# A change to a kernel

A Trainium2 kernel in raw Bass. Each change is traced through the code before it is run; then its result is given, and at the end why.

## The inputs

From the reference program:

~~~python
D_MODEL = 1024
BATCH = 1
SEQ = 256
DEPTH = 2
CONV_WIDTH = 512
CONV_GROUPS = 8
CONV_K = 3
MLA_HEADS = 8
MLA_Q_LORA = 256
MLA_KV_LORA = 128
MLA_NOPE = 64
MLA_ROPE = 32
MLA_V = 64
MLA_QK = MLA_NOPE + MLA_ROPE
ROPE_THETA = 10000.0
DIL_PATTERNS = ((128, 1), (512, 4), (2048, 16))
DIL_GROUPS = len(DIL_PATTERNS)
DIL_HEADS = 8
DIL_HEAD_DIM = 64
DIL_WIDTH = DIL_HEADS * DIL_HEAD_DIM
N_BRANCH = 3
Q_BLOCK = 128
EPS = 1e-6
SPLIT_SIZES = ((CONV_WIDTH,) * 4
               + (MLA_Q_LORA, MLA_KV_LORA, MLA_ROPE, MLA_HEADS * MLA_V)
               + (DIL_GROUPS * DIL_WIDTH,) * 3 + (DIL_WIDTH,)
               + (N_BRANCH * D_MODEL,))
SPLIT_POINTS = tuple(int(v) for v in np.cumsum(SPLIT_SIZES)[:-1])
N_IN = int(sum(SPLIT_SIZES))
DEPTH_2 = 1
CTX_LEN = 256
GRID_W = 64
HEAD_DIM = 64
GQA_HEADS = 8
GQA_KV_HEADS = 2
GQA_GROUP = GQA_HEADS // GQA_KV_HEADS
DIFF_HEADS = 4
DIFF_V_DIM = 2 * HEAD_DIM
MIX_WIDTH = GQA_HEADS * HEAD_DIM + DIFF_HEADS * DIFF_V_DIM
def setup_inputs(seed=0):
    out = dict(first_inputs(seed))
    for name, value in second_inputs(seed + 1).items():
        if name != "x":
            out[name + "_2"] = value
    return out
def setup_inputs(seed=0):
    import zlib
    import numpy as np
    out = dict(_drawn_inputs(seed))
    spreads = {}
    factors = {'conv_b': 3.55,
     'q_a_norm_g': 8.0,
     'kv_a_norm_g': 8.0,
     'mla_q_norm_g': 7.841,
     'mla_k_norm_g': 7.309,
     'dil_q_norm_g': 8.0,
     'dil_k_norm_g': 6.934,
     'g_attn_2': 4.295,
     'gqa_q_norm_2': 8.0,
     'gqa_k_norm_2': 8.0,
     'diff_subln_2': 22.935,
     'b_router_2': 42.808,
     'b_in_2': 52.11,
     'b_out_2': 64.0,
     'g_ffn_2': 7.562}
    for name, (base, spread) in spreads.items():
        noise = np.random.default_rng([zlib.crc32(name.encode()), seed]).standard_normal(out[name].shape)
        drawn = base * np.exp(spread * noise) if base else spread * noise
        out[name] = jnp.asarray(drawn.astype(out[name].dtype))
    for name, factor in factors.items():
        out[name] = (out[name] * factor).astype(out[name].dtype)
    return out
~~~

## The kernel

This version passes the check below. Parts that the changes do not touch are left out, as marked.

~~~python
from contextlib import ExitStack
import concourse.bass as bass
from concourse import mybir
F32 = mybir.dt.float32
F32R = mybir.dt.float32r
I32 = mybir.dt.int32
ALU = mybir.AluOpType
ACT = mybir.ActivationFunctionType
AX = mybir.AxisListType
P = 128
T = 256
TT = T // P
D = 1024
DC = D // P
LAYERS = 2
EPS = 1e-6
W = 512
HALF = 64
MQK, MROPE, MHEADS = 96, 32, 8
GROUPS, DHEADS = 3, 8
NEXP = 32
TOPK = 4
SLOTS = 64
MAXJOBS = 16
MASKED = -1.0e30
LRING = 2
PARTS = 3
RING = 4
MRING = 6
TILE = 8 * W
COL_AB, COL_AC, COL_AX, COL_AZ, COL_LORA = 0, 512, 1024, 1536, 2048
COL_BZ, COL_DQ, COL_DK, COL_DV, COL_CZ, COL_GATE = 2464, 2976, 4512, 6048, 7584, 8096
N_IN = 11168
LORA = 416
N_QKV = 2304
ADAS = 4
ADA_AFTER = {1: 1, 3: 2, 5: 3, 7: 4, 9: 5, 10: 6, 11: 7}
ADA_LOAD = {2: 1, 4: 2, 6: 3, 8: 4, 10: 5, 12: 6, 13: 7}
UNITS = [("ada", None, (0,))]
HEAD = len(UNITS)
LATENT = [("mq", None, (h, t)) for h in range(2) for t in range(TT)]
LATENT += [("mkv", None, (h, t)) for h in range(2) for t in range(TT)]
LONG = [("lora", ())] + [(kind, (g,)) for kind in ("dq", "dk", "dv") for g in range(GROUPS)]
# ... lines 44 to 50 left out
PREP = len(UNITS)
# ... lines 52 to 57 left out
FILL = len(UNITS)
UNITS += [("merge", 22 + b, (p, b)) for b in range(3) for p in range(4)]
MERGED = len(UNITS)
UNITS += [("out", 25 + n, (n, p)) for n in range(2) for p in range(2)]
NU = len(UNITS)
NT = 28
SPLIT = [(x[1], u) for u, x in enumerate(UNITS) if x[0] in ("lora", "dq", "dk", "dv", "z", "ac", "ax", "ab",
                                                            "az", "gate", "out") and x[2][-1] == 0
         or x[0] == "merge" and x[2][0] == 0]
NQ = 4 * len(SPLIT)
QUARTER = {u: 4 * i for i, (_, u) in enumerate(SPLIT)}
NQ_PREP, NQ_FILL, NQ_MERGED = QUARTER[PREP], QUARTER[FILL], QUARTER[MERGED]
assert NQ % PARTS == 0
NUSED = 3 * (NQ - NQ_MERGED + NQ_FILL) // 4
BANKS = 4
SHORT = [u for u, x in enumerate(UNITS) if x[0] in ("ada", "mq", "mkv")]
BANK = [BANKS + (SHORT.index(u) + 1) % 2 if u in SHORT else (u - sum(v < u for v in SHORT)) % BANKS for u in range(NU)]
PER_BANK = (NU - len(SHORT)) // BANKS
assert (NU - len(SHORT)) % BANKS == 0 and len(SHORT) % 2 == 0 and NT % LRING == 0
NORMED = [u for u, x in enumerate(UNITS) if x[0] in ("lora", "dq", "mq", "mkv", "dk")]
NN = len(NORMED)
MEANS = [[u] if UNITS[u][0] in ("mq", "mkv") else [u, u + 1] for u in NORMED
         if UNITS[u][0] in ("mq", "mkv") or UNITS[u][2][-1] == 0]
MEAN_OF = {u: i for i, us in enumerate(MEANS) for u in us}
NG = len(MEANS)
ZUNITS = [u for u, x in enumerate(UNITS) if x[0] in ("z", "az")]
TURN = {}
LONG_AT = [u for u in range(PREP) if u in QUARTER]
# ... lines 86 to 91 left out
QN = 6
JOBS = [("mla", h) for h in range(0, MHEADS, 2)]
JOBS += [("dil", h, t) for h in range(0, DHEADS, 2) for t in range(TT)]
NJ = len(JOBS)
NMLA = MHEADS // 2
ROUNDS = []
# ... lines 98 to 100 left out
NR = sum(map(len, ROUNDS))
FIRST_ROUND = [sum(map(len, ROUNDS[:j])) for j in range(NJ + 1)]
STEPS = [[(0, 1), (2,)] if job[0] == "dil" and job[2] == 1 else [(0, 1, 2)] for job in JOBS]
FIRST_STEP = [sum(map(len, STEPS[:j])) for j in range(NJ + 1)]
QUARTERS = [3, 4] + [3] * (NJ - 1)
assert sum(QUARTERS) == NQ_FILL - NQ_PREP
assert all(QUARTERS[j + 1] >= len(ROUNDS[j]) for j in range(NJ))
DONE_IN = [[PREP + u for u in range(FILL - PREP)
            if sum(QUARTERS[:s]) < 4 * (u // 2) + 4 <= sum(QUARTERS[:s + 1])] for s in range(NJ + 1)]
assert PREP + 2 in DONE_IN[2] and PREP + 6 in DONE_IN[4] and PREP + 8 in DONE_IN[6]
NM = NJ + 1
NTR = NN + NR
NS = FIRST_STEP[NJ] + 1
BUNITS = [("qa", 0, (t,)) for t in range(TT)]
BUNITS += [("ka", 1, (t,)) for t in (2, 3, 0, 1)]
BFIRST = len(BUNITS)
# ... lines 117 to 119 left out
BADA = len(BUNITS)
BUNITS += [("ada", 5 + n, (n,)) for n in range(4)]
BQKV = len(BUNITS)
BUNITS += [("out2", 9 + n, (n, p)) for n in range(2) for p in range(2)]
NBU = len(BUNITS)
LAG = 2
BTURNED = [u for u, x in enumerate(BUNITS) if x[0] in ("qa", "ka", "qb", "kb")]
BNORMED = [u for u, x in enumerate(BUNITS) if x[0] in ("qa", "ka")]
AHEADS, DIFFS = 8, 4
BJOBS = [("gqa", h, t) for h in range(0, AHEADS, 2) for t in range(TT)]
NGQA = len(BJOBS)
BJOBS += [("diff", h, t) for h in range(DIFFS) for t in range(TT)]
NBJ = len(BJOBS)
BROUNDS = [[[(w, c) for c in (2 * r, 2 * r + 1) for w in range(2)] for r in range(2)] if job[0] == "gqa" else
           [[(0, c) for c in range(4)]] for job in BJOBS]
BFIRST_ROUND = [sum(map(len, BROUNDS[:j])) for j in range(NBJ + 1)]
BHALVES = [4] + [2] * NGQA + [1] * (NBJ - NGQA)
assert all(BHALVES[j + 1] >= len(BROUNDS[j]) for j in range(NBJ))
assert sum(BHALVES) == 2 * (BQKV - BFIRST)
BDONE_IN = [[BFIRST + u for u in range(BQKV - BFIRST) if sum(BHALVES[:s]) < 2 * u + 2 <= sum(BHALVES[:s + 1])]
            for s in range(NBJ + 1)]
BFLIPS = [("turn", u) for u in range(BFIRST)]
# ... lines 142 to 144 left out
LAMBDA_INIT = 0.8 - 0.6 * 1.0
GLU_LIMIT = 7.0
GLU_ALPHA = 1.702
PAIRS = NEXP // 2
PARKED, NPARK = PAIRS, 2
assert PARKED % 2 == 0
LAYER_PARAMS = dict(norm_g=DC, b_gate=3 * DC, conv_w=12, conv_b=4, q_a=2, kv_a=1, dil_q=3, dil_k=3,
                    mla_q=MQK, mla_k=MQK)
BLOCK_PARAMS = dict(b_ada=48, g_attn=DC, g_ffn=DC, g_final=DC, subln=1, gqa_q=HALF,
                    gqa_k=HALF, lam=4 * HALF, b_router=NEXP, w_router=DC * NEXP)
CONSTS = dict(ident=P, cosm=2 * 32, sinm=2 * 32, mask=384, dist=GROUPS * 384, iota=2 * P,
              cosx=2 * 64, sinx=2 * 64, before=P, pick=2, expert=3 * NEXP, start=3 * NEXP, job=MAXJOBS)
def places(widths):
    at, out = 0, {}
    for name, n in widths.items():
        out[name] = (at, n)
        at += n
    return out, at
LP, NLP = places(LAYER_PARAMS)
BP, NBP = places(BLOCK_PARAMS)
CP, NCP = places(CONSTS)
CHAINED = dict(layer=111, pair=2, job=2)
def slope(g, h):
    return 2.0 ** (-8.0 * (g * DHEADS + h + 1) / (GROUPS * DHEADS))
def build(nc, c_in, xT, ctxT, consts, layer_params, block_params, w_in, w_uq, w_ukv, w_out_a, w_out_b, w_out_c,
          w_o, w_ada, w_qkv, w_o2, e_in, eb_in, e_out, eb_out, out, sizes=None, debug=None):
    PER = sizes or CHAINED
    with ExitStack() as ctx:
        def sb(name, shape, dt=F32):
            return ctx.enter_context(nc.sbuf_tensor(name, shape, dt))
        def sem(name):
            return ctx.enter_context(nc.semaphore(name))
        with ExitStack() as before_block:
            def early(name, shape, dt):
                return before_block.enter_context(nc.sbuf_tensor(name, shape, dt))
# ... lines 180 to 193 left out
        with nc.sbuf_tensor("h_hi", [P, DC, T], F32R) as h_hi:
            pass
        with nc.sbuf_tensor("parked_tiles", [P, NPARK, TILE], F32) as park:
            pass
        h = sb("h", [P, DC, T])
        LATENT_AT = 3 * 16 + 2 * 16 + 3 * 768 + 2 * W + TT * MROPE + 24 * T + TT * 3 * W
        with ExitStack() as before_space:
            before_space.enter_context(nc.sbuf_tensor("before_latent", [P, LATENT_AT], F32))
            latent_r = before_space.enter_context(nc.sbuf_tensor("latent_r", [P, 2 * MHEADS, T], F32R))
        space = sb("space", [P, 20888])
# ... lines 204 to 214 left out
        def take(*shape):
            n = 1
            for s in shape:
                n *= s
            v = space[:, top[0]:top[0] + n]
            top[0] += n
            if len(shape) == 2:
                return v.rearrange("p (a b) -> p a b", b=shape[1])
            if len(shape) == 3:
                return v.rearrange("p (a b c) -> p a b c", b=shape[1], c=shape[2])
            return v
# ... lines 226 to 288 left out
        onehot = take(2, SLOTS)
        sel = take(TT, P)
        selg = take(TT, 2 * P)
# ... lines 292 to 306 left out
        gate_half = take(TT, NEXP)
        gateT = take(T)
        pos = take(TT, 40)
# ... lines 310 to 320 left out
        def c_(name):
            a, n = CP[name]
            return cst[:, a:a + n]
        def l_(name, i=0, n=None):
            a, m = LP[name]
            a += layer_now[0] * NLP
            return par[:, a + i:a + i + (n or m)]
        def b_(name, i=0, n=None):
            a, m = BP[name]
            return bpar[:, a + i:a + i + (n or m)]
        ident = c_("ident")
        bank = [ctx.enter_context(nc.psum_tensor(f"bank{i}", [P, W], F32)) for i in range(BANKS)]
        score = ctx.enter_context(nc.psum_tensor("score", [P, 2 * W], F32))
        flip = ctx.enter_context(nc.psum_tensor("flip", [P, W], F32))
        mixed = ctx.enter_context(nc.psum_tensor("mixed", [P, W], F32))
# ... lines 336 to 376 left out
        bpar_loaded = sem("bpar_loaded")
# ... lines 378 to 402 left out
        table_ready = sem("table_ready")
# ... lines 404 to 413 left out
        onehot_ready = sem("onehot_ready")
        selg_ready = sem("selg_ready")
# ... lines 416 to 428 left out
        def bank_of(u):
            return bank[BANK[u]] if BANK[u] < BANKS else (mixed, score[:, W:2 * W])[BANK[u] - BANKS]
        def free_of(u):
            return bank_free[BANK[u]]
        def freed(l, u):
            return l * sum(b == BANK[u] for b in BANK) + sum(b == BANK[u] for b in BANK[:u]) + 2
        def done(l, u):
            return (l + 1) * NU + u + 1
        def split_count(l, k):
            return (l + 1) * NQ + k + 1
        def used_count(l, k):
            return (l + 1) * NUSED + 3 * ((k if k < NQ_FILL else k - NQ_MERGED + NQ_FILL) // 4) + k % 4 + 1
        def raw_part(k):
            tl, u = SPLIT[k // 4]
            if UNITS[u][0] == "merge":
                return ring[:, tl % LRING, :].rearrange("p (c n) -> p c n", c=4)[:, :, (k % 4) * T:(k % 4 + 1) * T]
            n = LORA if k < 4 else W
            return ring[:, tl % LRING, :].rearrange("p (c n) -> p c n", c=DC)[:, 2 * (k % 4):2 * (k % 4) + 2, 0:n]
        def split_part(w, k):
            if UNITS[SPLIT[k // 4][1]][0] == "merge":
                return w[:, k % PARTS, :, :].rearrange("p a (b n) -> p (a b) n", b=2)
            return w[:, k % PARTS, :, 0:LORA if k < 4 else W]
        def probs_of(j):
            n = 768 if len(STEPS[j]) == 2 else 384
            a = 0 if JOBS[j][0] == "dil" and n == 384 or JOBS[j][0] == "mla" and JOBS[j][1] % 4 == 0 else 768
            return pair_probs[:, a:a + 2 * n].rearrange("p (w n) -> p w n", w=2)
        def first_flip(j):
            return NN + FIRST_ROUND[j]
        def bdone(u):
            return (LAYERS + 1) * NU + u + 1
        def bfreed(u):
            return LAYERS * PER_BANK + u // BANKS + 2
        SCORE0, FLIP0, MIXED0 = LAYERS * NS, LAYERS * NTR, LAYERS * NM
        S_JOBS, S_SUB = 2, 2 + NBJ
        S_FFN, S_FINAL = S_SUB + 1, S_SUB + 2
        F_TOK = len(BFLIPS)
        F_MOE = F_TOK + 4
        M_ADA, M_LOGITS, M_POS, M_GATE = NBJ, 1 + NBJ, 2 + NBJ, 3 + NBJ
        M_END = M_GATE + 1
        def score_left(s):
            return SCORE0 + s + 1
        def job_flip(j, r):
            return FLIP0 + BFLIPS.index(("job", j, r))
        def block_sync(sp):
            sp.wait_ge(mixed_free, MIXED0 + 1)
            sp.dma_start(bpar, block_params).then_inc(bpar_loaded, 16)
            sp.dma_start(ctx_x, ctxT).then_inc(bpar_loaded, 16)
            sources = [(w_qkv, 0, W), (w_qkv, W, 256), (w_qkv, 768, W), (w_qkv, 1280, W), (w_qkv, 1792, W)]
            sources += [(w_ada, (LAYERS * 4 + n) * W, W) for n in range(4)]
# ... lines 478 to 489 left out
            def expert_tile(we, wo, j):
                if j < 4:
                    src = we.rearrange("(p j r) n -> p j (r n)", p=P, j=4)[:, j, :]
                else:
                    src = wo.rearrange("(b p a) n -> p b (a n)", p=P, b=2)[:, j - 4, :]
                sp.dma_start(ring[:, j, :], src).then_inc(mlanded[j], 16)
            def expert(e, m, first=0):
                we = e_in[bass.ds(e, 1)].rearrange("a k n -> (a k) n")
                wo = e_out[bass.ds(e, 1)].rearrange("a k n -> (a k) n")
                for j in range(first, MRING):
                    if j == 3:
                        sp.wait_ge(lin_done, m)
                    elif j == 5:
                        sp.wait_ge(eout_done, m)
                    else:
                        sp.wait_ge(mused, m * 4 + (0, 1, 2, 3, 3)[j] + 1)
                    sp.sem_inc(asked, 1)
                    expert_tile(we, wo, j)
# ... lines 508 to 514 left out
            sp.wait_ge(mix_ready, 1)
            sp.dma_start(bout[0:NEXP, :], eb_out).then_inc(bpar_loaded, 16)
            def park_tile(j):
                sp.dma_start(park[:, j, :], e_in[PARKED].rearrange("(p j r) n -> p j (r n)", p=P, j=4)[:, j, :]
                             ).then_inc(parked, 16)
            sp.wait_ge(unit_done, bdone(NBU - 1))
            park_tile(1)
            sp.wait_ge(table_ready, 1)
            sp.dma_start(bin_sb[0:NEXP, :], eb_in).then_inc(bpar_loaded, 16)
            sp.wait_ge(flipped, FLIP0 + F_TOK + 4)
            park_tile(0)
# ... lines 526 to 540 left out
        def ada_rows(pe, b, w8, parts):
            for k in parts:
                for g in range(4):
                    c = 4 * k + g
                    ins = pe.matmul(b[32 * g:32 * g + 32, :], silu[:, c, :], w8[:, c, :], start=k == 0, stop=k == 1,
                                    tile_position=(0, 32 * g))
            return ins
        def pick(pe, rows_, at):
            for m in range(4):
                ins = pe.matmul(mixed[:, at + 2 * m:at + 2 * m + 2], rows_[:, m * P:(m + 1) * P], c_("pick"),
                                start=True, stop=True)
            return ins
        def block_tensor(pe):
            pe.sem_inc(mused, 4)
            def start(u):
                tl = BUNITS[u][1]
                before = LAYERS * 16 * NT // LRING if tl % RING < LRING else 0
                pe.wait_ge(landed[tl % RING], before + 16 * (tl // RING + 1))
                pe.wait_ge(bank_free[u % BANKS], bfreed(u) - 1)
            def place(u):
                return bank[u % BANKS], ring[:, BUNITS[u][1] % RING, :].rearrange("p (c n) -> p c n", c=DC)
# ... lines 562 to 587 left out
            def turn(u):
                r = BTURNED.index(u)
                pe.wait_ge(bqn_ready, r + 1)
                pe.wait_ge(flip_free, FLIP0 + BFLIPS.index(("turn", u)) + 1)
                for i in range(2 if BUNITS[u][0] == "ka" else 4):
                    ins = pe.transpose(flip[:, i * P:(i + 1) * P], bqn[:, r % 2, i * P:(i + 1) * P], ident)
                ins.then_inc(flipped, 1)
            for u in range(BFIRST + LAG):
# ... lines 596 to 602 left out
            def bfill():
                u, part = BFIRST + bhalves[0] // 2, bhalves[0] % 2
                bhalves[0] += 1
                project(u, (part,))
            def scores(j):
                kind, hd, t = BJOBS[j]
                pe.wait_ge(score_free, score_left(S_JOBS + j))
                cols = slice(t * P, (t + 1) * P)
                for w in range(2):
                    rows = slice(HALF * w, HALF * w + HALF)
                    if kind == "gqa":
                        q, k = qaT[rows, hd // 2, cols], kaT[rows, hd // 4, :]
                    else:
                        q, k = qbT[rows, hd, cols], kbT[rows, hd, :]
                    ins = pe.matmul(score[:, W * w:W * w + W], q, k, start=True, stop=True)
                ins.then_inc(scored, 1)
            def values(j):
# ... lines 620 to 622 left out
                for r, blocks in enumerate(BROUNDS[j]):
                    pe.wait_ge(flip_free, job_flip(j, r) + 1)
                    for i, (w, c) in enumerate(blocks):
                        ins = pe.transpose(flip[:, i * P:(i + 1) * P], probs[:, j % 2, w * W + c * P:w * W + (c + 1) * P],
                                           ident)
                    ins.then_inc(flipped, 1)
                    bfill()
# ... lines 630 to 695 left out
            for t in range(TT):
                ins = pe.matmul(mixed[:, T + t * NEXP:T + (t + 1) * NEXP], gateT[0:NEXP, t * P:(t + 1) * P],
                                ident[0:NEXP, 0:NEXP], start=True, stop=True)
            ins.then_inc(logits_done, 1)
            for r in range(4):
                t, q = r // 2, r % 2
                pe.wait_ge(flip_free, FLIP0 + F_TOK + r + 1)
                for i in range(4):
                    ins = pe.transpose(flip[:, i * P:(i + 1) * P], h[:, 4 * q + i, t * P:(t + 1) * P], ident)
                ins.then_inc(flipped, 1)
            pe.wait_ge(chosen_ready, 1)
            pe.wait_ge(mixed_free, MIXED0 + M_POS + 1)
            pe.matmul(mixed[:, 0:32], c_("before"), chosen[:, 0, :], start=True, stop=True)
            pe.matmul(mixed[:, 32:64], c_("before"), chosen[:, 1, :], start=True, stop=False)
            pe.matmul(mixed[:, 32:64], ones, chosen[:, 0, :], start=False, stop=True)
            pe.matmul(mixed[:, 64:96], ones, chosen[:, 0, :], start=True, stop=False)
            pe.matmul(mixed[:, 64:96], ones, chosen[:, 1, :], start=False, stop=True).then_inc(mixed_done, 1)
            pe.wait_ge(gate_in, 2)
            pe.wait_ge(mixed_free, MIXED0 + M_GATE + 1)
            for t in range(TT):
                ins = pe.matmul(mixed[0:NEXP, t * P:(t + 1) * P], gate[:, t, :], ident, start=True, stop=True)
            ins.then_inc(mixed_done, 1)
            def bias_out():
                pe.wait_ge(mixed_free, MIXED0 + M_END + 1)
                pe.wait_ge(bpar_loaded, 64)
                for b in range(BANKS):
                    pe.wait_ge(bank_free[b], bfreed(NBU - BANKS + b))
                for c in range(DC):
                    pe.matmul(bank[c // 2][:, (c % 2) * T:(c % 2 + 1) * T], bout[0:NEXP, c * P:(c + 1) * P],
                              gateT[0:NEXP, :], start=c % 2 == 0, stop=False, skip_group_check=True)
            def gather(q, dst):
                for i in range(4):
                    for t in range(TT):
                        ins = pe.matmul(dst[:, i * P:(i + 1) * P], hTM[:, t, (4 * q + i) * P:(4 * q + i + 1) * P],
                                        sel[:, t, :], start=t == 0, stop=t == TT - 1)
                ins.then_inc(gathered_half, 1)
            glu_bank, lin_bank = score[:, 0:W], score[:, W:2 * W]
            def expert_in(m, hh, biased, here=False, behind=False):
                def product(j, r, which):
                    tile_ = park[:, j, :] if here and j < NPARK else ring[:, j, :]
                    wk = tile_[:, (2 * r + which) * D:(2 * r + which + 1) * D]
                    for blk in range(2):
                        ins = pe.matmul(score[HALF * blk:HALF * blk + HALF, which * W:(which + 1) * W],
                                        xs[:, 2 * j + r, HALF * hh:HALF * hh + HALF], wk[:, blk * W:(blk + 1) * W],
                                        start=j == 0 and r == 0, stop=j == 3 and r == 1)
                    return ins
                pe.wait_ge(glu_free, m + 1)
                pe.wait_ge(lin_free, m + 1)
                for j in range(3):
# ... lines 745 to 752 left out
                    if j == 1:
                        pe.wait_ge(onehot_ready, biased)
                        for which in range(2):
                            for blk in range(2):
                                at = which * D + blk * W
                                pe.matmul(score[HALF * blk:HALF * blk + HALF, which * W:(which + 1) * W],
                                          onehot[:, hh, :], bin_sb[:, at:at + W], start=False, stop=False)
                pe.wait_ge(mlanded[3], m * 16 + 16)
                for which in range(2):
                    for r in range(2):
                        ins = product(3, r, which)
                    ins.then_inc((glu_done, lin_done)[which], 1)
            def expert_out(m, hh):
                pe.wait_ge(act_in, m + 2)
                pe.wait_ge(eout_free, m + 1)
                for half in range(2):
                    pe.wait_ge(mlanded[4 + half], m * 16 + 16)
                    for a in range(4):
                        for side in range(2):
                            blk = side if hh == 0 else 1 - side
                            ins = pe.matmul(mixed[HALF * side:HALF * side + HALF, :],
                                            actT[:, hh, a * P + HALF * half:a * P + HALF * half + HALF],
                                            ring[:, 4 + half, a * D + blk * W:a * D + (blk + 1) * W],
                                            start=half == 0 and a == 0, stop=half == 1 and a == 3)
                    ins.then_inc((mused, eout_done)[half], 1)
            def turn_act(m, hh):
                pe.wait_ge(act_ready, m + 1)
                for a in range(4):
                    ins = pe.transpose(glu_bank[:, a * P:(a + 1) * P], lin[:, hh, a::4], ident)
                ins.then_inc(act_turned, 1)
            def turn_sel(n):
                pe.wait_ge(selg_ready, n)
                for half in range(2):
                    for t in range(TT):
                        ins = pe.transpose(flip[:, half * T + t * P:half * T + (t + 1) * P],
                                           selg[:, t, half * P:(half + 1) * P], ident)
                ins.then_inc(sel_turned, 1)
            def scatter(chunks):
                for c in chunks:
                    ins = pe.matmul(bank[c // 2][:, (c % 2) * T:(c % 2 + 1) * T],
                                    ys[:, c // 4, (c % 4) * P:(c % 4 + 1) * P], spread[:, c // 4, :], start=False,
                                    stop=False, skip_group_check=True)
                return ins
# ... lines 796 to 800 left out
            gather(1, lin_bank)
            def two_experts(i, first=False, here=False, behind=False):
                pe.wait_ge(rows_in, i * 2 + 2)
                pe.wait_ge(act_in, i * 2 + 1)
                expert_in(i * 2, 0, i + 1, here, behind)
                pe.wait_ge(eout_free, i * 2 + 1)
                if first:
                    bias_out()
                else:
                    pe.wait_ge(spread_in, i + 1)
                    scatter(range(0, 6))
                turn_act(i * 2, 0)
                if not first:
                    scatter(range(6, DC))
                turn_sel(i + 1)
                expert_out(i * 2, 0)
                expert_in(i * 2 + 1, 1, i + 1, behind=here or behind)
                pe.wait_ge(spread_in, i + 2)
                pe.wait_ge(sel_ready, i + 2)
                gather(0, flip)
                turn_act(i * 2 + 1, 1)
                pe.wait_ge(lin_free, i * 2 + 3)
                gather(1, lin_bank)
                expert_out(i * 2 + 1, 1)
            two_experts(0, first=True)
            with pe.Fori(1, PARKED // 2) as i:
                two_experts(i)
            two_experts(PARKED // 2, here=True)
            with pe.Fori(PARKED // 2 + 1, PAIRS) as i:
                two_experts(i, behind=True)
            pe.wait_ge(eout_free, NEXP + 1)
            scatter(range(DC)).then_inc(scattered, 1)
            n_jobs = pe.value_load(jobi[0:1, MAXJOBS:MAXJOBS + 1], min_val=0, max_val=MAXJOBS)
            with pe.If(n_jobs > 0):
                with pe.Fori(0, n_jobs) as i:
                    pe.wait_ge(rows_in, i * 2 + 2 * PAIRS + 2)
                    pe.wait_ge(sel_ready, i + PAIRS + 2)
                    gather(0, flip)
                    gather(1, lin_bank)
                    pe.wait_ge(rows_in, i * 2 + 2 * PAIRS + 4)
                    turn_sel(i + PAIRS + 1)
                    expert_in(i + NEXP, 0, i + PAIRS + 1, behind=True)
                    turn_act(i + NEXP, 0)
                    expert_out(i + NEXP, 0)
                    pe.wait_ge(spread_in, i + PAIRS + 2)
                    pe.wait_ge(eout_free, i + NEXP + 2)
                    scatter(range(DC)).then_inc(scattered, 1)
# ... lines 848 to 852 left out
        def block_scalar(act):
            act.wait_ge(bpar_loaded, 32)
            act.wait_ge(scored, SCORE0 + 1)
            act.activation(hc, ctx_x, ACT.Square).then_inc(bsquared, 1)
            act.wait_ge(lam_in, 1)
            act.activation(lam[:, 2:4], lam[:, 0:2], ACT.Exp).then_inc(lam_exp, 1)
            def stream_root(n, s):
                act.wait_ge(bvar, n)
                act.activation(brsx, bvarx, ACT.Sqrt).then_inc(broot, 1)
# ... lines 862 to 881 left out
            def unturn(u):
                kind, _, who = BUNITS[u]
                t = who[0]
                act.wait_ge(flipped, FLIP0 + BFLIPS.index(("turn", u)) + 1)
                v = flip[:, :].rearrange("p (a t) -> p a t", t=P)
                n = 2 if kind == "ka" else 4
                dst = dict(qa=qaT, ka=kaT, qb=qbT, kb=kbT)[kind][:, 0:n, t * P:(t + 1) * P]
                act.activation(dst, v[:, 0:n, :], ACT.Copy,
                               scale=HALF ** -0.5 if kind in ("qa", "qb") else 1.0).then_inc(flip_free, 1)
# ... lines 891 to 934 left out
            def gathered(n, q):
                act.wait_ge(gathered_half, n)
                src = (flip[:, :], score[:, W:2 * W])[q]
                act.activation(xs[:, 4 * q:4 * q + 4, :], src.rearrange("p (a t) -> p a t", t=P),
                               ACT.Copy).then_inc(rows_in, 1)
            def sel_spread(n):
                act.wait_ge(sel_turned, n)
                act.activation(spread.rearrange("p a t -> p (a t)"), flip[:, :], ACT.Copy).then_inc(spread_in, 1)
            def tanh(m, hh):
                act.wait_ge(glu_free, m + 2)
                act.activation(tanh_g[:, hh, :], glu[:, hh, :], ACT.Tanh, scale=GLU_ALPHA / 2).then_inc(glu_tanh, 1)
            def turned_in(m, hh):
                act.wait_ge(act_turned, m + 1)
                act.activation(actT[:, hh, :], score[:, 0:W], ACT.Copy).then_inc(act_in, 1)
            act.sem_inc(act_in, 1)
            act.sem_inc(spread_in, 1)
            gathered(1, 0)
            gathered(2, 1)
            with act.Fori(0, PAIRS) as i:
                tanh(i * 2, 0)
                turned_in(i * 2, 0)
# ... lines 956 to 960 left out
            n_jobs = act.value_load(jobi[0:1, MAXJOBS:MAXJOBS + 1], min_val=0, max_val=MAXJOBS)
            with act.If(n_jobs > 0):
                with act.Fori(0, n_jobs) as i:
                    gathered(i * 2 + 2 * PAIRS + 3, 0)
                    gathered(i * 2 + 2 * PAIRS + 4, 1)
                    sel_spread(i + PAIRS + 1)
                    tanh(i + NEXP, 0)
                    turned_in(i + NEXP, 0)
# ... lines 969 to 972 left out
        def block_vector(dve, link, steps, base):
            def to(shape, v, axis=1):
                return v.unsqueeze(axis).broadcast_to(shape)
            dve.wait_ge(bpar_loaded, 32)
            lv = b_("lam").rearrange("p (a n) -> p a n", a=4)
            for k in range(2):
                link(dve.tensor_tensor(lamt[:, k, :], lv[:, 2 * k, :], lv[:, 2 * k + 1, :], ALU.mult))
            dve.tensor_reduce(lam[:, 0:2], lamt, AX.X, ALU.add).then_inc(lam_in, 1)
            DONE_ADA = LAYERS * 4 * ADAS
# ... lines 982 to 1016 left out
                    def tab(name, hf):
                        at = t * 64 + ax * 32 + hf * 16
                        return c_(name)[:, at:at + 16].unsqueeze(1).broadcast_to([P, a, 16])
# ... lines 1020 to 1129 left out
            dve.wait_ge(unit_done, bdone(NBU - 1))
            for v in (bin_sb, pos, ext, sel, selg):
                ins = dve.memset(v, -1.0 if v is pos else -2.0 ** 126 if v is ext else 0.0)
            link(ins)
            dve.sem_inc(table_ready, 1)
# ... lines 1135 to 1154 left out
            link(dve.tensor_tensor(gate, gate, to([P, TT, NEXP], gsum[:, :, 2], 2), ALU.mult))
            dve.tensor_scalar(gate_half, gate, 0.5, None, ALU.mult).then_inc(gate_in, 1)
            dve.wait_ge(mixed_done, MIXED0 + M_POS + 1)
            link(dve.tensor_copy(cnt, mixed[:, 64:96]))
            pv = pos[:, :, 0:NEXP]
            dve.scalar_tensor_tensor(out=pv, in0=mixed[:, 0:64].rearrange("p (a e) -> p a e", a=2), scalar=1.0,
                                     in1=chosen, op0=ALU.add, op1=ALU.mult).then_inc(mixed_free, 1)
            dve.wait_ge(mixed_free, MIXED0 + M_POS + 2)
            link(dve.tensor_scalar(pv, pv, -1.0, None, ALU.add))
            dve.wait_ge(mixed_done, MIXED0 + M_GATE + 1)
            dve.tensor_copy(gateT[0:NEXP, :], mixed[0:NEXP, 0:T]).then_inc(mixed_free, 1)
            dve.wait_ge(gate_in, 2)
            def column(v, t, e):
                return v[:, t, bass.ds(e, 1)]
            iota = c_("iota")
            def select(hh, e):
                for t in range(TT):
                    ins = dve.tensor_scalar(sel[:, t, HALF * hh:HALF * hh + HALF], iota[:, 0:HALF], column(pos, t, e),
                                            None, ALU.is_equal)
                return ins
            select(0, 0)
            select(1, 1).then_inc(sel_ready, 1)
            for s_ in (glu_free, lin_free, eout_free):
                dve.sem_inc(s_, 1)
            for b in range(3):
                ins = dve.tensor_scalar(cand0[:, b * NEXP:(b + 1) * NEXP], cnt, SLOTS * (b + 1) + 0.5, None, ALU.is_gt)
            link(ins)
            src, s = cand0, 1
            k = 0
            while s < 96:
                dst = cand[:, k % 2, :]
                dve.tensor_copy(dst[:, 0:s], src[:, 0:s])
                link(dve.tensor_tensor(dst[:, s:96], src[:, s:96], src[:, 0:96 - s], ALU.add))
                src, s, k = dst, 2 * s, k + 1
            link(dve.tensor_copy(jobi[:, MAXJOBS:MAXJOBS + 1], src[:, 95:96]))
            link(dve.tensor_tensor(cand0, cand0, src, ALU.mult))
            jshape = [P, MAXJOBS, 96]
            link(dve.tensor_tensor(jt, to(jshape, cand0), to(jshape, c_("job"), 2), ALU.is_equal))
            for name, dst in (("expert", jobe), ("start", jobs_)):
                link(dve.tensor_tensor(jt2, jt, to(jshape, c_(name)), ALU.mult))
                link(dve.tensor_reduce(dst, jt2, AX.X, ALU.add))
            link(dve.tensor_copy(jobi[:, 0:MAXJOBS], jobe))
            dve.sem_inc(table_ready, 1)
            mark = steps[0]
            dve.wait_ge(bpar_loaded, 64)
            def onehots(hh, e):
                return dve.tensor_copy(onehot[:, hh, :], ident[:, bass.ds(e, 1)].broadcast_to([P, SLOTS]))
            def gates_of(hh, e, where):
                for t in range(TT):
                    quarters = selg[:, t, :].rearrange("p (a s) -> p a s", s=SLOTS)
                    dst = quarters[:, 0::3, :] if hh == 0 else quarters[:, 1:3, :]
                    ins = dve.tensor_scalar(dst, iota[:, 0:2 * SLOTS].rearrange("p (a s) -> p a s", s=SLOTS), where(t),
                                            column(gate_half, t, e), ALU.is_equal, ALU.mult)
                return ins
            def activate(m, hh):
                dve.wait_ge(glu_done, m + 1)
                dve.tensor_scalar(glu[:, hh, :], score[:, 0:W], GLU_LIMIT, None, ALU.min).then_inc(glu_free, 1)
                dve.wait_ge(lin_done, m + 1)
                dve.tensor_scalar(lin[:, hh, :], score[:, W:2 * W], GLU_LIMIT, -GLU_LIMIT, ALU.min,
                                  ALU.max).then_inc(lin_free, 1)
                dve.wait_ge(glu_tanh, m + 1)
                link(dve.scalar_tensor_tensor(out=glu[:, hh, :], in0=tanh_g[:, hh, :], scalar=1.0, in1=glu[:, hh, :],
                                              op0=ALU.add, op1=ALU.mult))
                dve.wait_ge(lin_free, m + 2)
                dve.scalar_tensor_tensor(out=lin[:, hh, :], in0=lin[:, hh, :], scalar=1.0, in1=glu[:, hh, :],
                                         op0=ALU.add, op1=ALU.mult).then_inc(act_ready, 1)
            def expert_rows(m, hh):
                dve.wait_ge(eout_done, m + 1)
                dve.tensor_copy(ys[0:HALF, hh, :], mixed[0:HALF, :])
                dve.tensor_copy(ys[HALF:P, 1 - hh, :], mixed[HALF:P, :]).then_inc(eout_free, 1)
            with dve.Fori(0, PAIRS) as i:
                base[0] = i * PER["pair"] + mark
                steps[0] = 0
                onehots(0, i * 2)
                onehots(1, i * 2 + 1).then_inc(onehot_ready, 1)
                gates_of(0, i * 2, lambda t: column(pos, t, i * 2))
                gates_of(1, i * 2 + 1, lambda t: column(pos, t, i * 2 + 1)).then_inc(selg_ready, 1)
                activate(i * 2, 0)
                select(0, i * 2 + 2)
                select(1, i * 2 + 3).then_inc(sel_ready, 1)
                expert_rows(i * 2, 0)
                activate(i * 2 + 1, 1)
                expert_rows(i * 2 + 1, 1)
                assert steps[0] == PER["pair"], steps[0]
            mark2 = mark + PAIRS * PER["pair"] + 1
            dve.wait_ge(scattered, 1)
            steps[0], base[0] = 0, mark + PAIRS * PER["pair"]
            link(dve.memset(selg, 0.0))
            n_jobs = dve.value_load(jobi[0:1, MAXJOBS:MAXJOBS + 1], min_val=0, max_val=MAXJOBS)
            with dve.If(n_jobs > 0):
                with dve.Fori(0, n_jobs) as i:
                    base[0] = i * PER["job"] + mark2
                    steps[0] = 0
                    e = dve.value_load(jobi[0:1, bass.ds(i, 1)], min_val=0, max_val=NEXP - 1)
                    dve.wait_ge(scattered, i + 1)
                    for t in range(TT):
                        ins = dve.tensor_tensor(posb[:, t, :], column(pos, t, e), jobs_[:, bass.ds(i, 1)], ALU.subtract)
                    link(ins)
                    onehots(0, e).then_inc(onehot_ready, 1)
                    gates_of(0, e, lambda t: posb[:, t, 0:1]).then_inc(selg_ready, 1)
                    for t in range(TT):
                        ins = dve.tensor_scalar(sel[:, t, 0:HALF], iota[:, 0:HALF], posb[:, t, 0:1], None, ALU.is_equal)
                    ins.then_inc(sel_ready, 1)
                    activate(i + NEXP, 0)
                    expert_rows(i + NEXP, 0)
                    assert steps[0] == PER["job"], steps[0]
            dve.wait_ge(scattered, n_jobs + 1)
            for c in range(DC):
# ... lines 1263 to 1276 left out
        def columns(weights, a, n):
            return weights[:, a:a + n].rearrange("(c p) n -> p c n", p=P)
        @block.sync
        def _(sp):
# ... lines 1281 to 1284 left out
            def slot_free(l, n):
                m = (n - LRING) % NT
                if m == NT - 1:
                    m -= LRING
                layer = l - 1 if n < LRING else l
                split = [u for tl, u in SPLIT if tl == m]
                if split:
                    sp.wait_ge(lo_done, split_count(layer, QUARTER[split[0]] + 3))
                else:
                    sp.wait_ge(unit_done, done(layer, max(u for u, x_ in enumerate(UNITS) if x_[1] == m)))
                sp.sem_inc(asked, 1)
            def tile(l, n, dst, src):
                slot_free(l, n)
                sp.dma_start(dst, src).then_inc(landed[n % LRING], 16)
            def slot(n):
                return ring[:, n % LRING, :].rearrange("p (c n) -> p c n", c=DC)
            for l in range(LAYERS):
                wl = w_in[bass.ds(l, 1)].rearrange("a k n -> (a k) n")
                starts = [COL_LORA] + [a + g * W for a in (COL_DQ, COL_DK, COL_DV) for g in range(GROUPS)]
                starts += [COL_BZ, COL_CZ, COL_AC, COL_AX, COL_GATE, COL_AB, COL_AZ]
                starts += [COL_GATE + i * W for i in range(1, 6)]
                def ada_half(n, l):
                    if n:
                        sp.wait_ge(unit_done, done(l, UNITS.index(("ada", None, (n - 1,)))))
                    elif l:
                        sp.wait_ge(free_of(MERGED - 1), freed(l - 1, MERGED - 1))
                    sp.sem_inc(asked, 1)
                    sp.dma_start(ada_sb, w_ada[:, bass.ds(l * 4 * W + n * T, T)].rearrange("(c p) n -> p c n", p=P)
                                 ).then_inc(ada_landed, 16)
                def latent_weights(l):
                    sp.dma_start(w_uq_sb, w_uq[bass.ds(l, 1)].rearrange("a (c p) n -> p (a c) n", p=P)).then_inc(uq_loaded, 16)
                    sp.dma_start(w_ukv_sb, w_ukv[bass.ds(l, 1)].rearrange("a p n -> p (a n)")).then_inc(uq_loaded, 16)
                for n, a in enumerate(starts):
                    if n in ADA_LOAD:
# ... lines 1319 to 1326 left out
                for b, wb in enumerate((w_out_a, w_out_b, w_out_c)):
                    tile(l, 22 + b, ring[:, (22 + b) % LRING, :].rearrange("p (c n) -> p c n", c=4),
                         wb[bass.ds(l, 1)].rearrange("a (c p) n -> p (a c) n", p=P))
                wol = w_o[bass.ds(l, 1)].rearrange("a k n -> (a k) n")
                for n in range(2):
                    tile(l, 25 + n, slot(25 + n), columns(wol, n * W, W))
# ... lines 1333 to 1348 left out
            def bank_left(l, u):
                pe.wait_ge(free_of(u), freed(l, u) - 1)
# ... lines 1351 to 1433 left out
            def fill(l):
                quarter(l, PREP + 2 * (taken[0] // 4), taken[0] % 4)
                taken[0] += 1
# ... lines 1437 to 1488 left out
            def sums(l, pieces):
                for i in pieces:
                    if i == 0:
                        pe.wait_ge(score_free, l * NS + 1)
                    pe.wait_ge(squared, l * 4 + i + 1)
                    for c in (2 * i, 2 * i + 1):
                        ins = pe.matmul(score[:, 0:T], ones, squares_x[:, c, :], start=c == 0, stop=c == DC - 1)
                    if i == 3:
                        ins.then_inc(scored, 1)
# ... lines 1498 to 1548 left out
            def squares_of(l, u, src, width):
                act.wait_ge(squares_used, l * NG + MEAN_OF[u] + 1)
                act.activation(square[:, 0:width], src, ACT.Square).then_inc(squares, 1)
            def squares_of_both(l, u, width):
                act.wait_ge(squares_used, l * NG + MEAN_OF[u] + 1)
                act.wait_ge(unit_done, done(l, u))
                act.activation(square2[:, 0, 0:width], bank_of(u)[:, 0:width], ACT.Square)
                act.wait_ge(unit_done, done(l, u + 1))
                act.activation(square2[:, 1, 0:width], bank_of(u + 1)[:, 0:width], ACT.Square).then_inc(squares, 1)
            def root(l, u):
                act.wait_ge(var_ready, l * NG + MEAN_OF[u] + 1)
                act.activation(rs, var, ACT.Sqrt).then_inc(rs_ready, 1)
# ... lines 1561 to 1633 left out
            def unflip_probs(l, j, r):
                rr = FIRST_ROUND[j] + r
                act.wait_ge(flipped, l * NTR + NN + rr + 1)
                if r == 0 and j >= 1:
                    act.wait_ge(mixed_done, l * NM + j + 1)
                n = len(ROUNDS[j][r]) * P
                act.activation(turned[:, rr % 2, 0:n], flip[:, 0:n], ACT.Copy).then_inc(flip_free, 1)
# ... lines 1641 to 1657 left out
            def round_branch(l, br):
                if br == 0:
                    act.wait_ge(conv_ready, l + 1)
                elif br == 1:
                    act.wait_ge(scored, l * NS + NMLA + 1)
                    act.wait_ge(mixed_free, l * NM + NMLA + 2)
                else:
                    act.wait_ge(unit_done, done(l, FILL - 1))
                    act.wait_ge(mixed_free, l * NM + NM + 1)
                act.activation(y_hi[br], (conv, yB, yC)[br], ACT.Copy).then_inc(y_rounded, 1)
            def stream_high(l, n, src):
                piece = slice(2 * (n % 4), 2 * (n % 4) + 2)
                act.wait_ge(stream_ready, l * 8 + n + 1)
                if n == 6:
                    act.wait_ge(unit_done, done(l, MERGED - 1))
                act.activation(h_hi[:, piece, :], src[:, piece, :], ACT.Copy).then_inc(stream_hi, 1)
            def squares_of_x(l, i):
                if l:
                    u = NU - 4 + i
                    act.wait_ge(free_of(u), freed(l - 1, u))
                else:
                    act.wait_ge(x_loaded[i // 2], 16)
                piece = slice(2 * i, 2 * i + 2)
                act.activation(squares_x[:, piece, :], x[:, piece, :], ACT.Square).then_inc(squared, 1)
# ... lines 1682 to 1738 left out
        def _(pool):
            pool.sem_inc(lo_done, NQ)
            for l in range(LAYERS):
                for k in range(NQ):
                    pool.wait_ge(hi_done, l * NQ + k + 1)
                    pool.tensor_tensor(split_part(w_lo, k), raw_part(k), split_part(w_hi, k),
                                       ALU.subtract).then_inc(lo_done, 1)
        @block.vector
        def _(dve):
            steps = [0]
            base = [0]
            def link(ins):
                steps[0] += 1
                ins.then_inc(chain, 1)
                dve.wait_ge(chain, base[0] + steps[0])
            dve.memset(ones, 1.0).then_inc(ones_ready, 1)
            for s in (score_free, mixed_free, squares_used, *bank_free):
# ... lines 1756 to 1771 left out
            def mean(dst, src, n):
                return dve.tensor_scalar(dst, src, 1.0 / n, EPS, ALU.mult, ALU.add)
            def heads(v, n):
                return v.rearrange("p (a b) -> p a b", b=n)
            def rotate(v, cos, sin, n):
                a = v.shape[1]
                r0 = rope[:, 0, 0:a * n].rearrange("p (a two n) -> p a two n", a=a, two=2)
                r1 = rope[:, 1, 0:a * n].rearrange("p (a two n) -> p a two n", a=a, two=2)
                full = [P, a, 2, n // 2]
                part = [P, a, n // 2]
                dve.tensor_tensor(r0, v, cos.broadcast_to(full), ALU.mult)
                dve.tensor_tensor(r1[:, :, 0, :], v[:, :, 1, :], sin[:, :, 0, :].broadcast_to(part), ALU.mult)
                link(dve.tensor_tensor(r1[:, :, 1, :], v[:, :, 0, :], sin[:, :, 1, :].broadcast_to(part), ALU.mult))
                return dve.tensor_tensor(v, r0, r1, ALU.add)
            def stream_low(l, n, src):
                piece = slice(2 * (n % 4), 2 * (n % 4) + 2)
                dve.wait_ge(stream_hi, l * 8 + n + 1)
                dve.tensor_tensor(h_lo[:, piece, :], src[:, piece, :], h_hi[:, piece, :],
                                  ALU.subtract).then_inc(hready, 1)
            def low_branch(l, n, br):
                dve.wait_ge(y_rounded, l * 3 + n + 1)
                dve.tensor_tensor(y_lo[br], (conv, yB, yC)[br], y_hi[br], ALU.subtract).then_inc(y_ready, 1)
            def normalize(l, u):
# ... lines 1795 to 1799 left out
                if kind == "mkv":
# ... lines 1801 to 1804 left out
                    dve.tensor_copy(mch[:, :, 0:HALF], kv[:, :, 0:HALF])
                    dve.tensor_copy(mch[:, :, HALF:MQK], kpe[:, t:t + 1, :].broadcast_to([P, 4, MROPE])).then_inc(copied, 1)
                    dve.tensor_copy(heads(mv[:, t, half * 256:(half + 1) * 256], HALF),
                                    kv[:, :, HALF:P]).then_inc(free_of(u), 1)
# ... lines 1809 to 1854 left out
            def evacuate(l, u):
# ... lines 1856 to 1873 left out
                elif kind == "ac":
                    dve.tensor_copy(conv[:, pair, :], both).then_inc(free, 1)
                elif kind == "ax":
                    dve.wait_ge(free_of(u - 2), freed(l, u - 2))
                    dve.tensor_tensor(up[:, pair, 2:T + 2], conv[:, pair, :], both, ALU.mult).then_inc(free, 1)
                elif kind == "ab":
                    dve.tensor_tensor(conv[:, pair, :], conv[:, pair, :], both, ALU.mult).then_inc(free, 1)
                elif kind == "az":
                    dve.wait_ge(free_of(u - 2), freed(l, u - 2))
# ... lines 1883 to 1912 left out
            def convolve(l, p):
                u = UNITS.index(("ax", 13, (p,)))
                dve.wait_ge(free_of(u), freed(l, u))
                for c in range(2 * p, 2 * p + 2):
                    link(dve.tensor_scalar(conv[:, c, :], up[:, c, 0:T], l_("conv_w", c, 1),
                                           l_("conv_b", c, 1), ALU.mult, ALU.add))
                    for tap in (1, 2):
                        link(dve.scalar_tensor_tensor(out=conv[:, c, :], in0=up[:, c, tap:tap + T],
                                                      scalar=l_("conv_w", 4 * tap + c, 1), in1=conv[:, c, :],
                                                      op0=ALU.mult, op1=ALU.add))
# ... lines 1923 to 1968 left out
            def gated(l, j):
                job = JOBS[j]
                dve.wait_ge(mixed_done, l * NM + j + 2)
                y = yB if job[0] == "mla" else yC
                cols = slice(0, T) if job[0] == "mla" else slice(job[2] * P, (job[2] + 1) * P)
                n = T if job[0] == "mla" else P
                dst = y[:, job[1] // 2, cols]
                dve.scalar_tensor_tensor(out=dst, in0=mixed[:, 0:n], scalar=0.5, in1=dst,
                                         op0=ALU.mult, op1=ALU.mult).then_inc(mixed_free, 1)
# ... lines 1978 to 2028 left out
def constants():
# ... lines 2030 to 2052 left out
    out["expert"] = np.broadcast_to(np.tile(np.arange(NEXP), 3), (P, 96))
# ... lines 2054 to 2058 left out
    def f(name):
        return np.ascontiguousarray(inputs[name])
    def fm(a):
        a = a.reshape(*a.shape[:-1], -1, P)
        return np.moveaxis(a, -1, 0)
    def rows(a):
        return np.broadcast_to(a.reshape(1, -1), (P, a.size))
# ... lines 2066 to 2099 left out
def kernel(**inputs):
# ... lines 2101 to 2105 left out
    args = [nc.dram_tensor(f"{name}_dram", a.shape, mybir.dt.from_np(a.dtype), kind="ExternalInput").ap()
            for name, a in arrays.items()]
    out = nc.dram_tensor("out_0_dram", (P, DC, T), F32, kind="ExternalOutput").ap()
# ... lines 2109 to 2113 left out
~~~

## The check

Each version is built for the chip and then run in the instruction-level simulator with its race detector on. The run must end, and the outputs must be finite and agree with the reference within bounds. A version can fail by a data race, a semaphore race, a deadlock, NaN or inf, wrong values, a read of memory that it has not written, or a refusal by the build. The simulator fills memory that was never written with NaN and refuses most reads of bytes that still belong to an earlier tile.

## Change 1, to the kernel above

~~~diff
--- before.py
+++ after.py
@@ -1176,6 +1176,21 @@
             select(1, 1).then_inc(sel_ready, 1)
             for s_ in (glu_free, lin_free, eout_free):
                 dve.sem_inc(s_, 1)
+            def onehots(hh, e):
+                return dve.tensor_copy(onehot[:, hh, :], ident[:, bass.ds(e, 1)].broadcast_to([P, SLOTS]))
+            def gates_of(hh, e, where):
+                for t in range(TT):
+                    quarters = selg[:, t, :].rearrange("p (a s) -> p a s", s=SLOTS)
+                    dst = quarters[:, 0::3, :] if hh == 0 else quarters[:, 1:3, :]
+                    ins = dve.tensor_scalar(dst, iota[:, 0:2 * SLOTS].rearrange("p (a s) -> p a s", s=SLOTS), where(t),
+                                            column(gate_half, t, e), ALU.is_equal, ALU.mult)
+                return ins
+            def masks_of(i):
+                onehots(0, i * 2)
+                onehots(1, i * 2 + 1).then_inc(onehot_ready, 1)
+                gates_of(0, i * 2, lambda t: column(pos, t, i * 2))
+                gates_of(1, i * 2 + 1, lambda t: column(pos, t, i * 2 + 1)).then_inc(selg_ready, 1)
+            masks_of(0)
             for b in range(3):
                 ins = dve.tensor_scalar(cand0[:, b * NEXP:(b + 1) * NEXP], cnt, SLOTS * (b + 1) + 0.5, None, ALU.is_gt)
             link(ins)
@@ -1195,17 +1210,6 @@
                 link(dve.tensor_reduce(dst, jt2, AX.X, ALU.add))
             link(dve.tensor_copy(jobi[:, 0:MAXJOBS], jobe))
             dve.sem_inc(table_ready, 1)
-            mark = steps[0]
-            dve.wait_ge(bpar_loaded, 64)
-            def onehots(hh, e):
-                return dve.tensor_copy(onehot[:, hh, :], ident[:, bass.ds(e, 1)].broadcast_to([P, SLOTS]))
-            def gates_of(hh, e, where):
-                for t in range(TT):
-                    quarters = selg[:, t, :].rearrange("p (a s) -> p a s", s=SLOTS)
-                    dst = quarters[:, 0::3, :] if hh == 0 else quarters[:, 1:3, :]
-                    ins = dve.tensor_scalar(dst, iota[:, 0:2 * SLOTS].rearrange("p (a s) -> p a s", s=SLOTS), where(t),
-                                            column(gate_half, t, e), ALU.is_equal, ALU.mult)
-                return ins
             def activate(m, hh):
                 dve.wait_ge(glu_done, m + 1)
                 dve.tensor_scalar(glu[:, hh, :], score[:, 0:W], GLU_LIMIT, None, ALU.min).then_inc(glu_free, 1)
@@ -1222,19 +1226,20 @@
                 dve.wait_ge(eout_done, m + 1)
                 dve.tensor_copy(ys[0:HALF, hh, :], mixed[0:HALF, :])
                 dve.tensor_copy(ys[HALF:P, 1 - hh, :], mixed[HALF:P, :]).then_inc(eout_free, 1)
-            with dve.Fori(0, PAIRS) as i:
-                base[0] = i * PER["pair"] + mark
-                steps[0] = 0
-                onehots(0, i * 2)
-                onehots(1, i * 2 + 1).then_inc(onehot_ready, 1)
-                gates_of(0, i * 2, lambda t: column(pos, t, i * 2))
-                gates_of(1, i * 2 + 1, lambda t: column(pos, t, i * 2 + 1)).then_inc(selg_ready, 1)
+            def two_experts(i):
                 activate(i * 2, 0)
                 select(0, i * 2 + 2)
                 select(1, i * 2 + 3).then_inc(sel_ready, 1)
                 expert_rows(i * 2, 0)
                 activate(i * 2 + 1, 1)
                 expert_rows(i * 2 + 1, 1)
+            mark = steps[0]
+            two_experts(0)
+            with dve.Fori(1, PAIRS) as i:
+                base[0] = i * PER["pair"] + mark
+                steps[0] = 0
+                masks_of(i)
+                two_experts(i)
                 assert steps[0] == PER["pair"], steps[0]
             mark2 = mark + PAIRS * PER["pair"] + 1
             dve.wait_ge(scattered, 1)
~~~

### Trace

1. The diff, hunk by hunk.
 - Hunk 1 moves `onehots` and `gates_of` up, adds `masks_of(i)`, and calls `masks_of(0)` right after the three `dve.sem_inc(s_, 1)`, before the job table. It touches `onehot`, `selg`, `onehot_ready` and `selg_ready`.
 - Hunk 2 removes the old definitions, `mark = steps[0]` and `dve.wait_ge(bpar_loaded, 64)`.
 - Hunk 3 adds `two_experts(i)` on VectorE, takes `mark` later, peels pair 0, and runs `dve.Fori(1, PAIRS)` with `masks_of(i)` first.

2. Is the data of `masks_of(0)` ready at its new place? `onehots(0, 0)` reads `ident`, a constant. `gates_of` reads `pos`, `gate_half` and `iota`. `pos` is finished by `link(dve.tensor_scalar(pv, pv, -1.0, ...))`, whose `link` waits on `chain`. `gate_half` increments `gate_in`, and `dve.wait_ge(gate_in, 2)` stands just before `select`. The memset of `selg` to 0.0 is linked before `table_ready`. The names `iota`, `column` and `select` are all defined above the call. Each read has a finished writer.

3. Are the new operands legal? `bass.ds(0, 1)` with a Python integer is already the form used by `select(0, 0)`. The tensors and engine are the same as in the old loop body, so no new kind of operand appears.

4. Do the chain counts survive the peel? `activate` holds one `link`, so a pair has two, equal to `PER["pair"]=2`. `masks_of` and `expert_rows` hold none. With M = `mark`, pair 0 uses steps M+1 and M+2 under the existing base. Trip i=1 has base M+2 and waits for M+3 and M+4; i=8 has base M+16; i=15 has base M+30 and ends at M+32. `mark2 = mark + 32 + 1` still matches, with the linked memset of `selg` as step M+33. The assertion sees 2.

5. Do the counts shared with the other engines survive? `onehot_ready` and `selg_ready` reach 1 from `masks_of(0)`, then i+1 on trip i, 16 after i=15. TensorE asks for `biased = i + 1` in pair i and `turn_sel(i + 1)`. `sel_ready` is 1 before the loop, 2 after the peeled pair, 17 at the end, and `gather` asks for i+2. The peeled calls use `glu_done` 1 and 2, `eout_done` 1 and 2, as before. The counts agree.

6. Does pair 1 overwrite `onehot` or `selg` too early? `masks_of(1)` follows `expert_rows(1, 1)`, which waits `eout_done` 2. TensorE queued its reads for pair 0 ahead of that matmul, and matmuls complete in program order per the Trainium skill's TensorE page. The order equals the old loop's.

7. Does table scratch such as `cand0`, `jt` or `jt2` overlap `onehot` or `selg`? Their `take` lines are left out, so no fault can rest on this.

8. What did the removed `dve.wait_ge(bpar_loaded, 64)` protect? The count is made of four loads: `bpar`, `ctx_x`, `bout` and `bin_sb`, 16 each. So 64 means `bin_sb[0:NEXP, :]` has landed. VectorE itself reads neither `bin_sb` nor `bout` in the pair loop. TensorE does: in `expert_in`, at `j == 1`, `pe.wait_ge(onehot_ready, biased)` is followed by a matmul whose moving operand is `bin_sb[:, at:at + W]`. Formerly `onehot_ready` reached 1 only after VectorE had passed 64, so this wait carried the load's completion over to TensorE.

9. Does TensorE have a wait of its own before that read? `pe.wait_ge(bpar_loaded, 64)` is in `bias_out`. In `two_experts(0, first=True)` the order is `expert_in(0, 0, 1, ...)`, then `bias_out()`. The first read of `bin_sb` is therefore queued ahead of that wait. Pair 0's second expert and all later pairs come behind it.

10. Does another path order the load before the read? `table_ready` 1 releases the issue of the DMA, not its completion. For the first expert `mlanded[j]` counts other DMAs of the same queue that `block_sync` issues ahead of this load, so it says nothing of it. `block_scalar` shows only `bpar_loaded` 32. `rows_in` and `act_in` come from ScalarE and say nothing of `bin_sb`. Part of `expert_in` before `if j == 1:`, part of `block_sync`, and the lines before `gather(1, lin_bank)` are left out; no printed line supplies the order.

11. Ranking. The unordered write by the DMA of `eb_in` against TensorE's read in the first expert exists on every schedule for a detector that follows waits, however early the DMA lands in time. The memset makes stale bytes 0.0, so NaN is not the first sign. Counts, chain and operands close. The forecast is a data race on `bin_sb`, with an unseen wait in `expert_in` or an equivalent order as the remaining way to pass.

Verdict before the run: it fails with a data race (chance of passing: 9 in 100).

### Result

The version failed with a data race.

~~~text
RaceCondition: Single-core race (core 0)
READ(space) without proper synchronization with prior op WRITE(space) that updates bpar_loaded to 64, but this READ only waited on bpar_loaded >= 32. The prior op is SDMA packets on HWDGE queue of SP (qSPDynamicHW) engines 0,1,2,3,4,5,6,7,8,9,10,11,12,13,14,15 (#100 on engine 0).
Prior Instruction I-316 :  SP DMACopy wait:S[table_ready]>=1 out=[dt.float32@space_set+9657:[[20888, 32], [1, 2048]]] in=[dt.float32@in_eb_in_dram_set:[[2048, 32], [1, 2048]]] queue=qSPDynamicHW mode=Copy oob_is_err=True cce_op=AluOpType.bypass single_packet=False ant_dge_precooked=True  update:S[bpar_loaded]+=16
Current Instruction I-7234 :  PE Matmult wait:S[onehot_ready]>=1 out=[dt.float32@score_set:[[1024, 64], [1, 512]]] in=[dt.float32@space_set+9657:[[20888, 128], [1, 512]], dt.float32@space_set+12729:[[20888, 128], [1, 64]]] start_tensor_calc=False stop_tensor_calc=False tile_size=(128, 64) tile_position=(0, 0) 
~~~

## Trying a fix

Steps 8 to 10 found this. I-316 is the SP load of `eb_in` into `bin_sb`, raising `bpar_loaded` to 64; I-7234 is the TensorE read at `j == 1`, holding only `bpar_loaded` 32. `onehot_ready` 1 no longer carries 64, so TensorE must wait there itself, leaving `masks_of(0)` early.

~~~diff
--- before.py
+++ after.py
@@ -752,4 +752,5 @@
                     ins.then_inc(mused, 1)
                     if j == 1:
+                        pe.wait_ge(bpar_loaded, 64)
                         pe.wait_ge(onehot_ready, biased)
                         for which in range(2):
~~~

The new wait stands directly before the first read of `bin_sb`, where `onehot_ready` 1 used to imply the same count, so it adds no cycle of waits; later trips find 64 already reached. `bout` keeps its own wait in `bias_out`. No count or space total changes. The remaining risk is a second fault from the early masks, such as table scratch sharing bytes with `onehot`, whose `take` lines are left out; the separate shapes make that unlikely. Chance of passing: 88 in 100.

The patched version passed the check.

The run confirms that a TensorE wait for 64 ahead of the first `bin_sb` read is enough; the patched version was not run on a chip. The patch cures the fault and keeps `masks_of(0)` early and the `j == 0` product ahead of the wait. It repeats the wait in later experts, where 64 is already reached, and makes the one in `bias_out` redundant. The forecast's "separate shapes" argument is a guess: shapes do not show where the left-out `take` lines place the scratch.

## Why change 1 failed

The deciding rule is the Trainium skill's DMA page: only the full completion count shows that data has landed. Before the change `dve.wait_ge(bpar_loaded, 64)` stood ahead of the first `onehots`, so a TensorE wait on `onehot_ready` brought that count with it. A chip is exposed too. If the load were late, the first expert would take biases that are still the memset's 0.0, wholly or in part; not run.

The trace in hindsight. The forecast was right, by the real cause. Steps 8 and 9 decided it and hold. The recount agrees: four loads make 64, two links a pair put the last pair at M+32 and the memset at M+33, and `sel_ready` is 17 after the last pair.

Step 10 left open whether an unseen wait orders the pair; the message settles it. Step 7 rested on left-out `take` lines. The failing run stopped at the race and says nothing of it, but the patched version leaves that placement alone and passed.

To carry over. When a wait is deleted because its own engine does not read the loaded data, list which later semaphore increments of that engine carried the load's completion to another engine. Then check that a wait which implies the load's completion stands ahead of the reader's first read, not merely ahead of a later one.
